# A change to a kernel

A Trainium2 kernel in Tile for eight cores. Each change is traced through the code before it is run; then its result is given, and at the end why.

## The inputs

From the reference program:

~~~python
D_MODEL = 1024
BATCH = 1
SEQ = 256
DEPTH = 1
N_HEADS = 8
HEAD_DIM = 64
ATTN_WIDTH = N_HEADS * HEAD_DIM
MOBA_BLOCK = 256
MOBA_TOPK = 3
Q_CHUNK = 64
NUM_BUCKETS = 32
MAX_DISTANCE = 128
POOL_WINDOWS = (2, 4, 8, 16)
POOL_GROUPS = 4
POOL_GROUP_DIM = 128
POOL_WIDTH = POOL_GROUPS * POOL_GROUP_DIM
N_BRANCHES = 2
IN_COLS = 3 * ATTN_WIDTH + POOL_WIDTH + N_BRANCHES * D_MODEL
N_EXPERTS = 32
TOP_K = 4
D_EXPERT = D_MODEL
SWIGLU_LIMIT = 7.0
SWIGLU_ALPHA = 1.702
EXPERT_BLOCK = 128
PLE_DIM = 256
RMS_EPS = 1e-6
kernel_name = "hybrid_moba_pool_moe_block"
_drawn_inputs = setup_float32
def setup_float32(seed: int = 0) -> dict:
    key = jax.random.key(0)
    ks = jax.random.split(key, 24)
    def nrm(k, shape, scale):
        return jax.random.normal(k, shape, jnp.float32) * scale
    D, E, F = D_MODEL, N_EXPERTS, D_EXPERT
    return {
        "x": nrm(ks[0], (BATCH, SEQ, D), 1.0),
        "p": nrm(ks[1], (DEPTH, BATCH, SEQ, PLE_DIM), 1.0),
        "rel_bias": nrm(ks[2], (NUM_BUCKETS, N_HEADS), 0.5),
        "norm_mix_g": 1.0 + nrm(ks[3], (DEPTH, D), 0.05),
        "w_in": nrm(ks[4], (DEPTH, D, IN_COLS), D ** -0.5),
        "pool_w": nrm(ks[5], (DEPTH, POOL_GROUPS, POOL_GROUP_DIM, POOL_GROUP_DIM), POOL_GROUP_DIM ** -0.5),
        "pool_scale": 1.0 + nrm(ks[6], (DEPTH, POOL_WIDTH), 0.1),
        "w_o_attn": nrm(ks[7], (DEPTH, ATTN_WIDTH, D), ATTN_WIDTH ** -0.5),
        "w_o_pool": nrm(ks[8], (DEPTH, POOL_WIDTH, D), POOL_WIDTH ** -0.5),
        "w_out": nrm(ks[9], (DEPTH, D, D), D ** -0.5),
        "norm_ffn_g": 1.0 + nrm(ks[10], (DEPTH, D), 0.05),
        "router_w": nrm(ks[11], (DEPTH, D, E), D ** -0.5),
        "router_b": nrm(ks[12], (DEPTH, E), 0.01),
        "w_gate_up": nrm(ks[13], (DEPTH, E, D, 2 * F), D ** -0.5),
        "b_gate_up": nrm(ks[14], (DEPTH, E, 2 * F), 0.02),
        "w_down": nrm(ks[15], (DEPTH, E, F, D), F ** -0.5),
        "b_down": nrm(ks[16], (DEPTH, E, D), 0.02),
        "norm_ple_g": 1.0 + nrm(ks[17], (DEPTH, D), 0.05),
        "w_ple_gate": nrm(ks[18], (DEPTH, D, D), D ** -0.5),
        "w_ple_proj": nrm(ks[19], (DEPTH, PLE_DIM, D), PLE_DIM ** -0.5),
        "norm_final_g": 1.0 + nrm(ks[20], (D,), 0.05),
    }
def setup_float32(seed=0):
    import zlib
    import numpy as np
    out = dict(_drawn_inputs(seed))
    spreads = {}
    factors = {'router_b': 2.729, 'b_gate_up': 6.04, 'b_down': 6.945, 'norm_ple_g': 7.255}
    for name, (base, spread) in spreads.items():
        noise = np.random.default_rng([zlib.crc32(name.encode()), seed]).standard_normal(out[name].shape)
        drawn = base * np.exp(spread * noise) if base else spread * noise
        out[name] = __import__('jax').numpy.asarray(drawn.astype(out[name].dtype))
    for name, factor in factors.items():
        out[name] = (out[name] * factor).astype(out[name].dtype)
    return out
def setup_inputs():
    return {k: jnp.asarray(v).astype(jnp.bfloat16) for k, v in setup_float32(0).items()}
~~~

## The kernel

This version passes the check below.

~~~python
import numpy as np
import concourse.bass as bass
from concourse import mybir
F32 = mybir.dt.float32
BF = mybir.dt.bfloat16
H16 = mybir.dt.float16
ALU = mybir.AluOpType
ACT = mybir.ActivationFunctionType
AX = mybir.AxisListType
AXES = ("core_a", "core_b", "hbm")
GROUPS = [list(range(8))]
EPS = 1e-6
def input_shard_spec():
    return {
        "w_in": (None, None, AXES),
        "rel_bias": (None, AXES),
        "w_gate_up": (None, AXES, None, None),
        "b_gate_up": (None, AXES, None),
        "w_down": (None, AXES, None, None),
        "b_down": (None, AXES, None),
    }
def _bucket_onehot():
    n = np.arange(256)
    large = 16 + (np.log(np.maximum(n, 1).astype(np.float32) / 16) / np.log(8.0) * 16).astype(np.int32)
    bucket = np.where(n < 16, n, np.minimum(large, 31))
    oh = np.zeros((33, 512), np.float32)
    for j in range(255):
        oh[32, j] = 1.0
    for j in range(255, 511):
        oh[bucket[j - 255], j] = 1.0
    oh[32, 511] = 1.0
    return oh
def _pool_tables():
    tabs = np.zeros((8, 128, 3, 128), np.float32)
    for d in range(8):
        w = (2, 4, 8, 16)[d // 2]
        a = np.zeros((256, 256), np.float32)
        for t in range(256):
            a[t, max(0, t + 1 - w):t + 1] = 1.0 / min(t + 1, w)
            a[t, t] -= 1.0
        at = a.T
        tabs[d, :, 0] = at[0:128, 0:128]
        tabs[d, :, 1] = at[0:128, 128:256]
        tabs[d, :, 2] = at[128:256, 128:256]
    return tabs
def kernel(tc, ins, outs):
    with (
        tc.sbuf_pool(name="main", bufs=1) as sb,
        tc.sbuf_pool(name="wts", bufs=31) as wpool,
        tc.sbuf_pool(name="work", bufs=2) as work,
        tc.psum_pool(name="ps", bufs=8) as psum,
        tc.tile_pool(name="dr", bufs=1, space=bass.MemoryType.DRAM) as dram,
    ):
        with tc.manual_schedule(engines={mybir.EngineType.PE, mybir.EngineType.DVE, mybir.EngineType.Activation, mybir.EngineType.SP}):
            _body(tc, ins, outs, sb, wpool, work, psum, dram)
def _body(tc, ins, outs, sb, wpool, work, psum, dram):
    nc = tc.nc
    V, S, G, T, SP = nc.vector, nc.scalar, nc.gpsimd, nc.tensor, nc.sync
    import ml_dtypes
    bf16 = ml_dtypes.bfloat16
    id_dram = nc.inline_tensor(np.eye(128).astype(bf16), name="identity")
    oh_dram = nc.inline_tensor(_bucket_onehot().astype(bf16), name="bucket_onehot")
    pool_dram = nc.inline_tensor(_pool_tables().reshape(8 * 128, 384).astype(np.float16), name="pool_tables")
    def ps(shape, dt=F32):
        return psum.tile(shape, dt, tag="b", name="b")
    pid = nc.partition_id()
    idb = sb.tile([128, 128], BF, name="idb")
    S.dma_start(out=idb[:], in_=id_dram[:, :])
    xt = sb.tile([128, 2, 1024], BF, tag="t3", name="xt")
    xv = ins["x"][0].rearrange("(a p) c -> p a c", p=128)
    for a in range(2):
        SP.dma_start(out=xt[:, a, :], in_=xv[:, a, :])
    gv = sb.tile([28, 128], BF, name="gv")
    S.dma_start(out=gv[0:8, :], in_=ins["norm_mix_g"][0].rearrange("(k p) -> k p", p=128))
    S.dma_start(out=gv[8:16, :], in_=ins["norm_ple_g"][0].rearrange("(k p) -> k p", p=128))
    S.dma_start(out=gv[16:24, :], in_=ins["norm_ffn_g"][0].rearrange("(k p) -> k p", p=128))
    S.dma_start(out=gv[24:28, :], in_=ins["pool_scale"][0].rearrange("(k p) -> k p", p=128))
    rb = sb.tile([33, 1], BF, name="rb")
    V.memset(rb[32:33, :], -1.0e30)
    S.dma_start(out=rb[0:32, :], in_=ins["rel_bias"][:, :])
    S.preload_act_table_set("natural_log_exp_and_others")
    stream = []
    def bulk(out, in_):
        i = SP.dma_start(out=out, in_=in_)
        if len(stream) >= 3:
            tc.add_manual_dep(i.ins, stream[-3].ins.name, mybir.DependencyInfo(mybir.DependencyClass.Sync, mybir.DependencyReason.DATA), reason="limit bulk loads in flight")
        stream.append(i)
    oh = sb.tile([33, 512], BF, name="oh")
    SP.dma_start(out=oh[:], in_=oh_dram[:, :])
    wv = ins["w_in"][0].rearrange("(k p) c -> p k c", p=128)
    win = []
    for h in range(2):
        t = wpool.tile([128, 4, 512], BF, tag="w", name="w")
        for k in range(2):
            SP.dma_start(out=t[:, 2 * k:2 * k + 2, :], in_=wv[:, 4 * h + 2 * k:4 * h + 2 * k + 2, :])
        win.append(t)
    gu_w, dn_w = {}, {}
    def gu_pieces():
        for P in range(2):
            for n in range(4):
                for kh in range(2):
                    for e in range(2):
                        t = wpool.tile([128, 4, 512], BF, tag="w", name="w")
                        src = ins["w_gate_up"][0, 2 * P + e].rearrange("(k p) f -> p k f", p=128)
                        bulk(t[:], src[:, 4 * kh:4 * kh + 4, 512 * n:512 * n + 512])
                        gu_w[P, n, e, kh] = t
                        yield
    gu_it = gu_pieces()
    def more(n=1):
        for _ in range(n):
            next(gu_it)
    ones32 = sb.tile([128, 1], F32, name="ones32")
    V.memset(ones32[:], 1.0)
    oneb = sb.tile([128, 128], BF, name="oneb")
    V.memset(oneb[:], 1.0)
    epst = sb.tile([128, 1], F32, name="epst")
    V.memset(epst[:], EPS)
    upb = sb.tile([128, 128], BF, name="upb")
    G.affine_select(out=upb[:], in_=oneb[:], pattern=[[1, 128]], compare_op=ALU.is_gt, fill=0.0, base=0, channel_multiplier=-1)
    iota = sb.tile([128, 64], F32, name="iota")
    G.iota(iota[:], pattern=[[1, 64]], base=0, channel_multiplier=0, allow_small_or_imprecise_dtypes=True)
    id32 = sb.tile([128, 128], F32, name="id32")
    idh = sb.tile([128, 128], H16, name="idh")
    q32 = sb.tile([128, 4, 32], F32, name="q32")
    ea = sb.tile([128, 2, 32], BF, name="ea")
    sel = sb.tile([128, 8, 64], BF, name="sel")
    def rsqrt_mean(out, ssum, n):
        S.activation(out, ssum, ACT.Ln, bias=epst[0:n, :], scale=1.0 / 1024)
        S.activation(out, out, ACT.Exp, scale=-0.5)
    hankel_d = dram.tile([1, 512], BF, name="hankel_d")
    bvec = sb.tile([1, 512], BF, name="bvec")
    more()
    pt = sb.tile([128, 3, 128], H16, name="pt")
    SP.dma_start(out=pt[:].rearrange("p a b -> p (a b)"), in_=pool_dram[bass.ds(pid * 128, 128), :])
    more()
    tps = []
    for k2 in range(4):
        tp = ps([128, 2, 256], BF)
        for kk in range(2):
            for a in range(2):
                T.transpose(tp[:, kk, 128 * a:128 * a + 128], xt[:, a, 128 * (2 * k2 + kk):128 * (2 * k2 + kk) + 128], idb[:])
        tps.append(tp)
    gT = sb.tile([128, 28], F32, name="gT")
    gps = ps([128, 28], BF)
    T.transpose(gps[:], gv[:], idb[0:28, 0:28])
    V.tensor_copy(gT[:], gps[:])
    bps = ps([1, 512])
    T.matmul(bps[:], lhsT=rb[:], rhs=oh[:], start=True, stop=True)
    xT = sb.tile([128, 8, 256], H16, tag="t4", name="xT")
    for k2 in range(4):
        if k2 % 2 == 0:
            V.tensor_tensor(out=xT[:, 2 * k2:2 * k2 + 2, :], in0=tps[k2][:], in1=gT[:, 2 * k2:2 * k2 + 2].unsqueeze(2).to_broadcast([128, 2, 256]), op=ALU.mult)
        else:
            for kk in range(2):
                S.activation(xT[:, 2 * k2 + kk, :], tps[k2][:, kk, :], ACT.Copy, scale=gT[:, 2 * k2 + kk:2 * k2 + kk + 1])
    V.tensor_copy(bvec[:], bps[:])
    V.tensor_copy(idh[:], idb[:])
    V.tensor_copy(id32[:], idb[:])
    ssq = sb.tile([128, 2], F32, name="ssq")
    rst = sb.tile([128, 2], F32, name="rst")
    junk = sb.tile([128, 2, 1024], BF, tag="t1", name="junk")
    for a in range(2):
        S.activation(junk[:, a, :], xt[:, a, :], ACT.Square, accum_out=ssq[:, a:a + 1])
    rsqrt_mean(rst[:], ssq[:], 128)
    SP.dma_start(out=hankel_d[:, :], in_=bvec[:])
    more(2)
    hk = sb.tile([128, 2, 256], BF, name="hk")
    hd = hankel_d[:, :]
    SP.dma_start(out=hk[:], in_=bass.AP(hd.tensor, hd.offset, [[1, 128], [128, 2], [1, 256]]))
    more()
    woa = sb.tile([64, 8, 2, 64], BF, name="woa")
    wop = sb.tile([128, 4, 2, 64], BF, name="wop")
    for h in range(2):
        SP.dma_start(out=woa[:, :, h, :], in_=ins["w_o_attn"][0].rearrange("(k p) (h c) -> p k h c", p=64, h=2)[:, :, h, bass.ds(pid * 64, 64)])
        more()
        SP.dma_start(out=wop[:, :, h, :], in_=ins["w_o_pool"][0].rearrange("(k p) (h c) -> p k h c", p=128, h=2)[:, :, h, bass.ds(pid * 64, 64)])
        more()
    pw = sb.tile([128, 4, 2, 128], BF, name="pw")
    SP.dma_start(out=pw[64:128], in_=ins["pool_w"][0].rearrange("g (j p) d -> p g j d", p=64))
    more()
    wout = sb.tile([128, 1024], BF, name="wout")
    for h in range(2):
        SP.dma_start(out=wout[64 * h:64 * h + 64, :], in_=ins["w_out"][0, 512 * h:512 * h + 512, :][bass.ds(pid * 64, 64), :])
        more()
    xo = sb.tile([128, 256], BF, name="xo")
    pown = sb.tile([32, 256], BF, name="pown")
    pov = ins["p"][0, 0].rearrange("(a r) c -> a r c", a=2)
    for q in range(4):
        for a in range(2):
            SP.dma_start(out=xo[32 * q + 16 * a:32 * q + 16 * a + 16, :],
                         in_=ins["x"][0, 128 * a:128 * a + 128, 256 * q:256 * q + 256][bass.ds(pid * 16, 16), :])
        more()
    rw = sb.tile([128, 8, 32], BF, name="rw")
    SP.dma_start(out=rw[:], in_=ins["router_w"][0].rearrange("(k p) e -> p k e", p=128))
    gffn = sb.tile([128, 256], BF, name="gffn")
    gfin = sb.tile([128, 256], BF, name="gfin")
    gf = ins["norm_ffn_g"][0, :]
    SP.dma_start(out=gffn[:], in_=bass.AP(gf.tensor, gf.offset, [[256, 4], [0, 32], [1, 256]]))
    rbias = sb.tile([32, 32], BF, name="rbias")
    SP.dma_start(out=rbias[:], in_=ins["router_b"][0:1, :].to_broadcast([32, 32]))
    more()
    bgu = sb.tile([128, 2048], BF, name="bgu")
    G.memset(bgu[:], 0.0)
    SP.dma_start(out=bgu[0:4, :], in_=ins["b_gate_up"][0])
    SP.dma_start(out=bgu[4:8, 0:1024], in_=ins["b_down"][0])
    more()
    gf = ins["norm_final_g"][:]
    SP.dma_start(out=gfin[:], in_=bass.AP(gf.tensor, gf.offset, [[256, 4], [0, 32], [1, 256]]))
    for a in range(2):
        SP.dma_start(out=pown[16 * a:16 * a + 16, :], in_=pov[a][bass.ds(pid * 16, 16), :])
    for _ in gu_it:
        pass
    wproj = sb.tile([128, 2, 1024], BF, name="wproj")
    wpg = {}
    def load_wpg(i):
        wpg[i] = wpool.tile([128, 2, 1024], BF, tag="w", name="w")
        bulk(wpg[i][:], ins["w_ple_gate"][0].rearrange("(k p) f -> p k f", p=128)[:, 2 * i:2 * i + 2, :])
    for q in range(4):
        for P in range(2):
            for e in range(2):
                t = wpool.tile([128, 8, 256], BF, tag="w", name="w")
                src = ins["w_down"][0, 2 * P + e].rearrange("(k p) f -> p k f", p=128)
                last = (q, P, e) == (3, 1, 1)
                for ks in (slice(0, 4), slice(4, 8)) if last else (slice(0, 8),):
                    bulk(t[:, ks], src[:, ks, 256 * q:256 * q + 256])
                dn_w[q, P, e] = t
        if q == 2:
            load_wpg(0)
    for i in range(1, 4):
        load_wpg(i)
    for k in range(2):
        bulk(wproj[:, k, :], ins["w_ple_proj"][0][128 * k:128 * k + 128, :])
    pj = sb.tile([128, 2, 512], H16, tag="t5", name="pj")
    pps = [ps([128, 512]) for a in range(2)]
    for k in range(8):
        for a in range(2):
            T.matmul(pps[a][:], lhsT=xT[:, k, 128 * a:128 * a + 128], rhs=win[k // 4][:, k % 4, :], start=(k == 0), stop=(k == 7))
    S.activation(pj[:, 0, :], pps[0][:], ACT.Copy, scale=rst[:, 0:1])
    V.tensor_scalar(out=pj[:, 1, :], in0=pps[1][:], scalar1=rst[:, 1:2], scalar2=None, op0=ALU.mult)
    rc = sb.tile([128, 8, 2, 64], H16, name="rc")
    with tc.collective(replica_groups=GROUPS, shared_outs=[rc[:]], sems=1) as cc:
        (sem,) = cc.sems
        cc.remote_dma_broadcast_einops(rc[:], pj[:], remote_sem=sem, rearrange="R p a (S c) -> S p R a c")
        cc.wait_inc(sem, 16, acquire=[rc[:]])
    r32 = sb.tile([128, 32], F32, name="r32")
    V.tensor_reduce(out=r32[:], in_=idb[:].rearrange("p (r j) -> p j r", r=4), axis=AX.X, op=ALU.add)
    V.tensor_copy(q32[:], r32[:].unsqueeze(1).to_broadcast([128, 4, 32]))
    V.memset(ea[:], 0.0)
    r16 = sb.tile([128, 16], F32, name="r16")
    V.tensor_reduce(out=r16[:], in_=idb[:].rearrange("p (r j) -> p j r", r=8), axis=AX.X, op=ALU.add)
    for a in range(2):
        V.tensor_copy(ea[:, a, 16 * a:16 * a + 16], r16[:])
    V.tensor_copy(sel[:], idb[:, 0:8].unsqueeze(2).to_broadcast([128, 8, 64]))
    qk = sb.tile([64, 2, 256], H16, name="qk")
    qkp = ps([64, 2, 256], H16)
    for r in range(2):
        for a in range(2):
            T.transpose(qkp[:, r, 128 * a:128 * a + 128], rc[:, r, a, :], idh[:])
    V.tensor_copy(qk[:], qkp[:])
    sp_ = ps([128, 2, 256])
    for a in range(2):
        T.matmul(sp_[:, a, :], lhsT=qk[:, 0, 128 * a:128 * a + 128], rhs=qk[:, 1, :], start=True, stop=True)
    sc = sb.tile([128, 2, 256], F32, tag="t6", name="sc")
    V.scalar_tensor_tensor(out=sc[:], in0=sp_[:], scalar=0.125, in1=hk[:, :, ::-1], op0=ALU.mult, op1=ALU.add)
    mx = sb.tile([128, 2], F32, name="mx")
    V.tensor_reduce(out=mx[:], in_=sc[:], axis=AX.X, op=ALU.max, negate=True)
    pr = sb.tile([128, 2, 256], H16, name="pr")
    sm = sb.tile([128, 2], F32, name="sm")
    for a in range(2):
        S.activation(pr[:, a, :], sc[:, a, :], ACT.Exp, bias=mx[:, a:a + 1], accum_out=sm[:, a:a + 1])
    rs = sb.tile([128, 2], F32, name="rs")
    V.reciprocal(rs[:], sm[:])
    for a in range(2):
        V.tensor_scalar(out=pr[:, a, :], in0=pr[:, a, :], scalar1=rs[:, a:a + 1], scalar2=None, op0=ALU.mult)
    ptp = ps([128, 3, 128], H16)
    for i, (a, kt) in enumerate(((0, 0), (1, 0), (1, 1))):
        T.transpose(ptp[:, i, :], pr[:, a, 128 * kt:128 * kt + 128], idh[:])
    pT = sb.tile([128, 3, 128], H16, name="pT")
    V.tensor_copy(pT[:], ptp[:])
    ap_ = ps([128, 256])
    T.matmul(ap_[0:64, 0:128], lhsT=rc[:, 2, 0, :], rhs=pT[:, 0, :], start=True, stop=True)
    T.matmul(ap_[0:64, 128:256], lhsT=rc[:, 2, 0, :], rhs=pT[:, 1, :], start=True, stop=False)
    T.matmul(ap_[0:64, 128:256], lhsT=rc[:, 2, 1, :], rhs=pT[:, 2, :], start=False, stop=True)
    T.matmul(ap_[64:128, 0:128], lhsT=rc[:, 3, 0, :], rhs=pt[:, 0, :], start=True, stop=True)
    T.matmul(ap_[64:128, 128:256], lhsT=rc[:, 3, 0, :], rhs=pt[:, 1, :], start=True, stop=False)
    T.matmul(ap_[64:128, 128:256], lhsT=rc[:, 3, 1, :], rhs=pt[:, 2, :], start=False, stop=True)
    am = sb.tile([128, 256], H16, name="am")
    V.tensor_copy(am[:], ap_[:])
    ag = sb.tile([128, 8, 256], H16, tag="t1", name="ag")
    with tc.collective(replica_groups=GROUPS, shared_outs=[ag[:]], sems=1) as cc:
        (sem,) = cc.sems
        cc.remote_dma_broadcast_einops(ag[:], am[:], remote_sem=sem, repeat="R p f -> S p R f")
        cc.wait_inc(sem, 16, acquire=[ag[:]])
    sg = sb.tile([128, 2, 256], F32, tag="t7", name="sg")
    for b in range(2):
        gp = ps([128, 256], H16)
        for h in range(2):
            for a in range(2):
                T.transpose(gp[64 * h:64 * h + 64, 128 * a:128 * a + 128], rc[:, 4 + 2 * b + h, a, :], idh[:])
        S.activation(sg[:, b, :], gp[:], ACT.Exp, scale=-1.0)
    S.activation(sg[:], sg[:], ACT.Ln, bias=ones32[:, 0:1])
    S.activation(sg[:], sg[:], ACT.Exp, scale=-1.0)
    pl = sb.tile([128, 4, 256], H16, tag="t5", name="pl")
    for g2 in range(2):
        plp = ps([128, 2, 256])
        for gg in range(2):
            g = 2 * g2 + gg
            for j in range(2):
                T.matmul(plp[:, gg, :], lhsT=pw[64:128, g, j, :], rhs=ag[64:128, 2 * g + j, :], start=(j == 0), stop=(j == 1))
        V.tensor_tensor(out=pl[:, 2 * g2:2 * g2 + 2, :], in0=plp[:], in1=gT[:, 24 + 2 * g2:26 + 2 * g2].unsqueeze(2).to_broadcast([128, 2, 256]), op=ALU.mult)
    oa = ps([128, 256])
    for r in range(8):
        T.matmul(oa[:], lhsT=woa[:, r].rearrange("p h c -> p (h c)"), rhs=ag[0:64, r, :], start=(r == 0), stop=(r == 7))
    op = ps([128, 256])
    for g in range(4):
        T.matmul(op[:], lhsT=wop[:, g].rearrange("p h c -> p (h c)"), rhs=pl[:, g, :], start=(g == 0), stop=(g == 3))
    m0 = sb.tile([128, 256], F32, name="m0")
    V.tensor_tensor(out=m0[:], in0=oa[:], in1=sg[:, 0, :], op=ALU.mult)
    m1 = sb.tile([128, 256], F32, name="m1")
    V.tensor_tensor(out=m1[:], in0=op[:], in1=sg[:, 1, :], op=ALU.mult)
    mT = sb.tile([128, 256], H16, name="mT")
    V.tensor_tensor(out=mT[:], in0=m0[:], in1=m1[:], op=ALU.add)
    x2p = sb.tile([128, 2, 1024], H16, tag="t3", name="x2p")
    for a in range(2):
        for n in range(2):
            xp = ps([128, 512])
            T.matmul(xp[:], lhsT=mT[:, 128 * a:128 * a + 128], rhs=wout[:, 512 * n:512 * n + 512], start=True, stop=True)
            if n == 0:
                V.tensor_copy(x2p[:, a, 512 * n:512 * n + 512], xp[:])
            else:
                S.activation(x2p[:, a, 512 * n:512 * n + 512], xp[:], ACT.Copy)
    rwf = sb.tile([128, 8, 32], F32, name="rwf")
    V.tensor_tensor(out=rwf[:], in0=rw[:], in1=gT[:, 16:24].unsqueeze(2).to_broadcast([128, 8, 32]), op=ALU.mult)
    rx = sb.tile([128, 4, 2, 256], H16, tag="t2", name="rx")
    with tc.collective(replica_groups=GROUPS, shared_outs=[rx[:]], sems=1) as cc:
        (sem,) = cc.sems
        for q in range(4):
            cc.remote_dma_broadcast_einops(rx[:, q], x2p[:, :, 256 * q:256 * q + 256], remote_sem=sem, rearrange="R (S j) a c -> S (R j) a c")
        cc.wait_inc(sem, 64, acquire=[rx[:]])
    x2s = ps([128, 256])
    for a in range(2):
        for q in range(4):
            T.matmul(x2s[32 * q:32 * q + 32, :], lhsT=ea[:, a, :], rhs=rx[:, q, a, :], start=(a == 0), stop=(a == 1), skip_group_check=True, tile_position=(0, 32 * q))
    x2 = sb.tile([128, 256], F32, name="x2")
    V.tensor_tensor(out=x2[:], in0=x2s[:], in1=xo[:], op=ALU.add)
    def own_rstd(src, nm):
        j2 = work.tile([128, 256], BF, name="j2")
        s1 = sb.tile([128, 1], F32, name="s1" + nm)
        S.activation(j2[:], src, ACT.Square, accum_out=s1[:])
        sp2 = ps([128, 1])
        T.matmul(sp2[:], lhsT=q32[:].rearrange("p a b -> p (a b)"), rhs=s1[:], start=True, stop=True)
        r1 = sb.tile([128, 1], F32, name="r1" + nm)
        rsqrt_mean(r1[:], sp2[:], 128)
        return r1
    r2 = own_rstd(x2[:], "ffn")
    hf = sb.tile([128, 256], BF, name="hf")
    V.scalar_tensor_tensor(out=hf[:], in0=x2[:], scalar=r2[:], in1=gffn[:], op0=ALU.mult, op1=ALU.mult)
    xTp = ps([128, 2, 128])
    for h in range(2):
        T.transpose(xTp[:, h, :], x2[:, 128 * h:128 * h + 128], id32[:])
    x2T = sb.tile([128, 2, 128], F32, name="x2T")
    V.tensor_copy(x2T[:], xTp[:])
    lp = ps([32, 32])
    for q in range(4):
        for h in range(2):
            T.matmul(lp[:], lhsT=x2T[:, h, 32 * q:32 * q + 32], rhs=rwf[:, 2 * q + h, :], start=(q + h == 0), stop=(q == 3 and h == 1))
    lg = sb.tile([32, 32], F32, name="lg")
    V.scalar_tensor_tensor(out=lg[:], in0=lp[:], scalar=r2[0:32, :], in1=rbias[:], op0=ALU.mult, op1=ALU.add)
    t8 = sb.tile([32, 8], F32, name="t8")
    V.max(out=t8[:], in_=lg[:])
    i8 = sb.tile([32, 8], mybir.dt.uint32, name="i8")
    V.max_index(out=i8[:], in_max=t8[:], in_values=lg[:])
    i8f = sb.tile([32, 8], F32, name="i8f")
    V.tensor_copy(i8f[:], i8[:])
    nm = sb.tile([32, 1], F32, name="nm")
    V.tensor_scalar(out=nm[:], in0=t8[:, 0:1], scalar1=-1.0, scalar2=None, op0=ALU.mult)
    eg = sb.tile([32, 4], F32, name="eg")
    es = sb.tile([32, 1], F32, name="es")
    S.activation(eg[:], t8[:, 0:4], ACT.Exp, bias=nm[:], accum_out=es[:])
    S.preload_act_table_set("silu_and_others")
    er = sb.tile([32, 1], F32, name="er")
    V.reciprocal(er[:], es[:])
    V.tensor_scalar(out=eg[:], in0=eg[:], scalar1=er[:], scalar2=None, op0=ALU.mult)
    wr = sb.tile([32, 32], F32, name="wr")
    for i in range(4):
        if i == 0:
            V.tensor_scalar(out=wr[:], in0=iota[0:32, 0:32], scalar1=i8f[:, 0:1], scalar2=eg[:, 0:1], op0=ALU.is_equal, op1=ALU.mult)
        else:
            wt_ = work.tile([32, 32], F32, name="wt_")
            V.tensor_scalar(out=wt_[:], in0=iota[0:32, 0:32], scalar1=i8f[:, i:i + 1], scalar2=eg[:, i:i + 1], op0=ALU.is_equal, op1=ALU.mult)
            V.tensor_tensor(out=wr[:], in0=wr[:], in1=wt_[:], op=ALU.add)
    hfa = sb.tile([128, 2, 1024], BF, tag="t1", name="hfa")
    wra = sb.tile([128, 2, 32], F32, name="wra")
    with tc.collective(replica_groups=GROUPS, shared_outs=[hfa[:], wra[:]], sems=1) as cc:
        (sem,) = cc.sems
        for q in range(4):
            cc.remote_dma_broadcast_einops(hfa[:, :, 256 * q:256 * q + 256], hf[32 * q:32 * q + 32, :], remote_sem=sem, repeat="R (a j) c -> S (R j) a c", sizes={"a": 2})
        cc.remote_dma_broadcast_einops(wra[:], wr[:], remote_sem=sem, repeat="R (a j) c -> S (R j) a c", sizes={"a": 2})
        cc.wait_inc(sem, 80, acquire=[hfa[:], wra[:]])
    vpid = V.partition_id()
    wl = sb.tile([128, 2, 4], F32, name="wl")
    V.tensor_copy(wl[:], wra[:, :, bass.ds(vpid * 4, 4)])
    mk = sb.tile([128, 2, 4], BF, name="mk")
    V.tensor_scalar(out=mk[:], in0=wl[:], scalar1=0.0, scalar2=None, op0=ALU.is_gt)
    cp = ps([128, 2, 4])
    T.matmul(cp[:, 0, :], lhsT=upb[:], rhs=mk[:, 0, :], start=True, stop=True)
    T.matmul(cp[:, 1, :], lhsT=oneb[:], rhs=mk[:, 0, :], start=True, stop=False)
    T.matmul(cp[:, 1, :], lhsT=upb[:], rhs=mk[:, 1, :], start=False, stop=True)
    pos = sb.tile([128, 2, 4], F32, name="pos")
    big = sb.tile([128, 2, 4], F32, name="big")
    V.tensor_scalar(out=big[:], in0=mk[:], scalar1=-1000.0, scalar2=1000.0, op0=ALU.mult, op1=ALU.add)
    V.tensor_tensor(out=pos[:], in0=cp[:], in1=big[:], op=ALU.add)
    one = sb.tile([128, 2, 4, 64], BF, name="one")
    onw = sb.tile([128, 2, 4, 64], BF, name="onw")
    for a in range(2):
        V.tensor_tensor(out=one[:, a], in0=iota[:].unsqueeze(1).to_broadcast([128, 4, 64]), in1=pos[:, a].unsqueeze(2).to_broadcast([128, 4, 64]), op=ALU.is_equal)
        V.tensor_tensor(out=onw[:, a], in0=one[:, a], in1=wl[:, a].unsqueeze(2).to_broadcast([128, 4, 64]), op=ALU.mult)
    hg = sb.tile([128, 8, 256], BF, tag="t4", name="hg")
    for k2 in range(4):
        gp2 = ps([128, 2, 256])
        for kk in range(2):
            for a in range(2):
                T.matmul(gp2[:, kk, :], lhsT=hfa[:, a, 128 * (2 * k2 + kk):128 * (2 * k2 + kk) + 128], rhs=one[:, a].rearrange("p e s -> p (e s)"), start=(a == 0), stop=(a == 1))
        if k2 % 2 == 0:
            V.tensor_copy(hg[:, 2 * k2:2 * k2 + 2, :], gp2[:])
        else:
            S.activation(hg[:, 2 * k2:2 * k2 + 2, :], gp2[:], ACT.Copy)
    cw = sb.tile([128, 2, 256], BF, name="cw")
    cwp = ps([128, 2, 256], BF)
    for P in range(2):
        for a in range(2):
            T.transpose(cwp[:, P, 128 * a:128 * a + 128], onw[:, a, 2 * P:2 * P + 2, :].rearrange("p e s -> p (e s)"), idb[:])
    V.tensor_copy(cw[:], cwp[:])
    hT = {}
    for P in range(2):
        hT[P] = sb.tile([128, 8, 128], BF, tag=f"t{6 + P}", name=f"hT{P}")
    def gate_up(P, n):
        gu = ps([128, 512])
        for k in range(9):
            for e in range(2):
                ge = 2 * P + e
                o = gu[64 * e:64 * e + 64, :]
                if k < 8:
                    T.matmul(o, lhsT=hg[:, k, 64 * ge:64 * ge + 64], rhs=gu_w[P, n, e, k // 4][:, k % 4, :], start=(k == 0), stop=False, skip_group_check=True)
                else:
                    T.matmul(o, lhsT=sel[:, ge, :], rhs=bgu[:, 512 * n:512 * n + 512], start=False, stop=True, skip_group_check=True)
        gl = work.tile([128, 256], F32, name="gl")
        V.tensor_scalar(out=gl[:], in0=gu[:, 0::2], scalar1=7.0, scalar2=None, op0=ALU.min)
        ln = work.tile([128, 256], F32, name="ln")
        V.tensor_scalar(out=ln[:], in0=gu[:, 1::2], scalar1=1.0, scalar2=8.0, op0=ALU.add, op1=ALU.min)
        si = work.tile([128, 256], F32, name="si")
        S.activation(si[:], gl[:], ACT.Silu, scale=1.702)
        hd_ = work.tile([128, 256], BF, name="hd_")
        V.scalar_tensor_tensor(out=hd_[:], in0=ln[:], scalar=-6.0, in1=si[:], op0=ALU.max, op1=ALU.mult)
        return hd_
    def hidden_T(P, n, hd_):
        htp = ps([128, 2, 128], BF)
        for i in range(2):
            T.transpose(htp[:, i, :], hd_[:, 128 * i:128 * i + 128], idb[:])
        S.activation(hT[P][:, 2 * n:2 * n + 2, :], htp[:], ACT.Copy, scale=1.0 / 1.702)
    prev = None
    for P in range(2):
        for n in range(4):
            hd_ = gate_up(P, n)
            if prev is not None:
                hidden_T(*prev)
            prev = (P, n, hd_)
    def down(q, P, paired):
        yp = ps([128, 256])
        def mm(e, k):
            o = yp[64 * e:64 * e + 64, :]
            if k == 0:
                T.matmul(o, lhsT=sel[:, 4 + 2 * P + e, :], rhs=bgu[:, 256 * q:256 * q + 256], start=True, stop=False, skip_group_check=True)
            else:
                T.matmul(o, lhsT=hT[P][:, k - 1, 64 * e:64 * e + 64], rhs=dn_w[q, P, e][:, k - 1, :], start=False, stop=(k == 8), skip_group_check=True)
        order = [(e, k) for k in range(9) for e in range(2)] if paired else [(e, k) for e in range(2) for k in range(9)]
        for e, k in order:
            mm(e, k)
        yb = work.tile([128, 256], BF, tag=f"yb{P}", name="yb")
        V.tensor_copy(yb[:], yp[:])
        return yb
    mo = sb.tile([128, 4, 2, 256], BF, tag="t3", name="mo")
    rm = [sb.tile([128, 2, 256], BF, name=f"rm{q}") for q in range(4)]
    def combine(q, yb):
        cb = [ps([128, 256]) for a in range(2)]
        for P in range(2):
            for a in range(2):
                T.matmul(cb[a][:], lhsT=cw[:, P, 128 * a:128 * a + 128], rhs=yb[P][:], start=(P == 0), stop=(P == 1))
        V.tensor_copy(mo[:, q, 0], cb[0][:])
        S.activation(mo[:, q, 1], cb[1][:], ACT.Copy)
    def own_scale(s1, nm):
        sp2 = ps([128, 1])
        T.matmul(sp2[:], lhsT=q32[:].rearrange("p a b -> p (a b)"), rhs=s1[:], start=True, stop=True)
        r1 = sb.tile([128, 1], F32, name="r1" + nm)
        rsqrt_mean(r1[:], sp2[:], 128)
        return r1
    x3 = sb.tile([128, 256], F32, name="x3")
    hpT = sb.tile([128, 4, 2, 32], BF, name="hpT")
    s3 = sb.tile([128, 1], F32, name="s3")
    j3 = sb.tile([128, 256], BF, name="j3")
    ple = {}
    def ple_quarter(q):
        if q == 0:
            ple["gz"] = ps([128, 256])
        qs = slice(32 * q, 32 * q + 32)
        xs = ps([128, 256])
        for a in range(2):
            T.matmul(xs[qs, :], lhsT=ea[:, a, :], rhs=rm[q][:, a, :], start=(a == 0), stop=(a == 1), skip_group_check=True, tile_position=(0, 32 * q))
        V.tensor_tensor(out=x3[qs, :], in0=xs[qs, :], in1=x2[qs, :], op=ALU.add)
        S.activation(j3[qs, :], x3[qs, :], ACT.Square, accum_out=s3[qs, :])
        hpp = ps([128, 2, 32])
        for h in range(2):
            T.transpose(hpp[:, h, :], x3[qs, 128 * h:128 * h + 128], id32[qs, qs])
        V.tensor_tensor(out=hpT[:, q], in0=hpp[:], in1=gneg[:, 2 * q:2 * q + 2].unsqueeze(2).to_broadcast([128, 2, 32]), op=ALU.mult)
        if q == 3:
            ple["r3"] = own_scale(s3, "ple")
        for h in range(2):
            for n in range(4):
                T.matmul(ple["gz"][32 * n:32 * n + 32, :], lhsT=hpT[:, q, h, :], rhs=wpg[q][:, h, 256 * n:256 * n + 256], start=(q + h == 0), stop=(q == 3 and h == 1), skip_group_check=True, tile_position=(0, 32 * n))
    with tc.collective(replica_groups=GROUPS, shared_outs=[r[:] for r in rm], sems=4) as cc:
        def send(q):
            cc.remote_dma_broadcast_einops(rm[q][:], mo[:, q], remote_sem=cc.sems[q], rearrange="R (S j) a c -> S (R j) a c")
        def recv(q):
            cc.wait_inc(cc.sems[q], 16, acquire=[rm[q][:]])
        y0 = down(0, 0, True)
        hidden_T(*prev)
        ybs = {0: y0, 1: down(0, 1, True)}
        S.preload_act_table_set("natural_log_exp_and_others")
        gneg = sb.tile([128, 8], F32, name="gneg")
        V.tensor_scalar(out=gneg[:], in0=gT[:, 8:16], scalar1=-1.0, scalar2=None, op0=ALU.mult)
        pTp = ps([128, 2, 32], BF)
        for k in range(2):
            T.transpose(pTp[:, k, :], pown[:, 128 * k:128 * k + 128], idb[0:32, 0:32])
        poT = sb.tile([128, 2, 32], BF, name="poT")
        V.tensor_copy(poT[:], pTp[:])
        for q in range(1, 4):
            y0 = down(q, 0, True)
            combine(q - 1, ybs)
            send(q - 1)
            recv(q - 1)
            if q >= 2:
                ple_quarter(q - 2)
            ybs = {0: y0, 1: down(q, 1, q < 3)}
        combine(3, ybs)
        send(3)
        recv(3)
        ple_quarter(2)
    ple_quarter(3)
    sgz = sb.tile([128, 256], F32, name="sgz")
    S.activation(sgz[:], ple["gz"][:], ACT.Exp, scale=ple["r3"][:])
    S.activation(sgz[:], sgz[:], ACT.Ln, bias=ones32[:, 0:1])
    S.activation(sgz[:], sgz[:], ACT.Exp, scale=-1.0)
    ppp = ps([128, 256])
    for k in range(2):
        for n in range(4):
            T.matmul(ppp[32 * n:32 * n + 32, :], lhsT=poT[:, k, :], rhs=wproj[:, k, 256 * n:256 * n + 256], start=(k == 0), stop=(k == 1), skip_group_check=True, tile_position=(0, 32 * n))
    x4 = sb.tile([128, 256], F32, name="x4")
    V.tensor_tensor(out=x4[:], in0=ppp[:], in1=sgz[:], op=ALU.mult)
    V.tensor_tensor(out=x4[:], in0=x4[:], in1=x3[:], op=ALU.add)
    s4 = sb.tile([128, 1], F32, name="s4")
    S.activation(j3[:], x4[:], ACT.Square, accum_out=s4[:])
    fo = sb.tile([128, 256], BF, name="fo")
    V.tensor_tensor(out=fo[:], in0=x4[:], in1=gfin[:], op=ALU.mult)
    r4 = own_scale(s4, "fin")
    fa = sb.tile([128, 2, 1024], BF, tag="t2", name="fa")
    ra = sb.tile([128, 2, 1], F32, name="ra")
    with tc.collective(replica_groups=GROUPS, shared_outs=[fa[:], ra[:]], sems=2) as cc:
        for q in range(4):
            cc.remote_dma_broadcast_einops(fa[:, :, 256 * q:256 * q + 256], fo[32 * q:32 * q + 32, :], remote_sem=cc.sems[0], repeat="R (a j) c -> S (R j) a c", sizes={"a": 2})
        cc.remote_dma_broadcast_einops(ra[:], r4[0:32, :], remote_sem=cc.sems[1], repeat="R (a j) c -> S (R j) a c", sizes={"a": 2})
        cc.wait_inc(cc.sems[0], 64, acquire=[fa[:]])
        cc.wait_inc(cc.sems[1], 16, acquire=[ra[:]])
    fs = sb.tile([128, 2, 1024], BF, tag="t4", name="fs")
    ov = outs[0][0].rearrange("(a p) c -> p a c", p=128)
    V.tensor_scalar(out=fs[:, 0, :], in0=fa[:, 0, :], scalar1=ra[:, 0, :], scalar2=None, op0=ALU.mult)
    SP.dma_start(out=ov[:, 0, :], in_=fs[:, 0, :])
    S.activation(fs[:, 1, :], fa[:, 1, :], ACT.Copy, scale=ra[:, 1, :])
    S.dma_start(out=ov[:, 1, :], in_=fs[:, 1, :])
~~~

## The check

Each version is built for the chip and then run in the instruction-level simulator with its race detector on. The run must end, and the outputs must be finite and agree with the reference within bounds. A version can fail by a data race, a semaphore race, a deadlock, NaN or inf, wrong values, a read of memory that it has not written, or a refusal by the build. The simulator fills memory that was never written with NaN and refuses most reads of bytes that still belong to an earlier tile. Tile gives a tile its slot at its first write; tiles of one tag take their slots in the order in which the code first writes them, while other ready work may be reordered; a deadlock over slots is found when the kernel is built.

## Change 1, to the kernel above

~~~diff
--- before.py
+++ after.py
@@ -10,6 +10,7 @@
 AXES = ("core_a", "core_b", "hbm")
 GROUPS = [list(range(8))]
 EPS = 1e-6
+CAP = 64
 def input_shard_spec():
     return {
         "w_in": (None, None, AXES),
@@ -46,7 +47,7 @@
 def kernel(tc, ins, outs):
     with (
         tc.sbuf_pool(name="main", bufs=1) as sb,
-        tc.sbuf_pool(name="wts", bufs=31) as wpool,
+        tc.sbuf_pool(name="wts", bufs=30) as wpool,
         tc.sbuf_pool(name="work", bufs=2) as work,
         tc.psum_pool(name="ps", bufs=8) as psum,
         tc.tile_pool(name="dr", bufs=1, space=bass.MemoryType.DRAM) as dram,
@@ -117,6 +118,8 @@
     V.memset(epst[:], EPS)
     upb = sb.tile([128, 128], BF, name="upb")
     G.affine_select(out=upb[:], in_=oneb[:], pattern=[[1, 128]], compare_op=ALU.is_gt, fill=0.0, base=0, channel_multiplier=-1)
+    acc = sb.tile([128, 2, 1024], BF, name="acc")
+    G.memset(acc[:], 0.0)
     iota = sb.tile([128, 64], F32, name="iota")
     G.iota(iota[:], pattern=[[1, 64]], base=0, channel_multiplier=0, allow_small_or_imprecise_dtypes=True)
     id32 = sb.tile([128, 128], F32, name="id32")
@@ -406,6 +409,10 @@
     T.matmul(cp[:, 0, :], lhsT=upb[:], rhs=mk[:, 0, :], start=True, stop=True)
     T.matmul(cp[:, 1, :], lhsT=oneb[:], rhs=mk[:, 0, :], start=True, stop=False)
     T.matmul(cp[:, 1, :], lhsT=upb[:], rhs=mk[:, 1, :], start=False, stop=True)
+    cnp = ps([128, 4])
+    for a in range(2):
+        T.matmul(cnp[:], lhsT=oneb[:], rhs=mk[:, a, :], start=(a == 0), stop=(a == 1))
+    cnt = sb.tile([1, 5], mybir.dt.int32, name="cnt")
     pos = sb.tile([128, 2, 4], F32, name="pos")
     big = sb.tile([128, 2, 4], F32, name="big")
     V.tensor_scalar(out=big[:], in0=mk[:], scalar1=-1000.0, scalar2=1000.0, op0=ALU.mult, op1=ALU.add)
@@ -415,6 +422,8 @@
     for a in range(2):
         V.tensor_tensor(out=one[:, a], in0=iota[:].unsqueeze(1).to_broadcast([128, 4, 64]), in1=pos[:, a].unsqueeze(2).to_broadcast([128, 4, 64]), op=ALU.is_equal)
         V.tensor_tensor(out=onw[:, a], in0=one[:, a], in1=wl[:, a].unsqueeze(2).to_broadcast([128, 4, 64]), op=ALU.mult)
+    V.tensor_copy(cnt[:, 0:4], cnp[0:1, :])
+    V.tensor_reduce(out=cnt[:, 4:5], in_=cnp[0:1, :], axis=AX.X, op=ALU.max)
     hg = sb.tile([128, 8, 256], BF, tag="t4", name="hg")
     for k2 in range(4):
         gp2 = ps([128, 2, 256])
@@ -434,6 +443,16 @@
     hT = {}
     for P in range(2):
         hT[P] = sb.tile([128, 8, 128], BF, tag=f"t{6 + P}", name=f"hT{P}")
+    def swiglu(gu, m):
+        gl = work.tile([128, 256], F32, name="gl")
+        V.tensor_scalar(out=gl[0:m, :], in0=gu[0:m, 0::2], scalar1=7.0, scalar2=None, op0=ALU.min)
+        ln = work.tile([128, 256], F32, name="ln")
+        V.tensor_scalar(out=ln[0:m, :], in0=gu[0:m, 1::2], scalar1=1.0, scalar2=8.0, op0=ALU.add, op1=ALU.min)
+        si = work.tile([128, 256], F32, name="si")
+        S.activation(si[0:m, :], gl[0:m, :], ACT.Silu, scale=1.702)
+        hd_ = work.tile([128, 256], BF, name="hd_")
+        V.scalar_tensor_tensor(out=hd_[0:m, :], in0=ln[0:m, :], scalar=-6.0, in1=si[0:m, :], op0=ALU.max, op1=ALU.mult)
+        return hd_
     def gate_up(P, n):
         gu = ps([128, 512])
         for k in range(9):
@@ -444,15 +463,7 @@
                     T.matmul(o, lhsT=hg[:, k, 64 * ge:64 * ge + 64], rhs=gu_w[P, n, e, k // 4][:, k % 4, :], start=(k == 0), stop=False, skip_group_check=True)
                 else:
                     T.matmul(o, lhsT=sel[:, ge, :], rhs=bgu[:, 512 * n:512 * n + 512], start=False, stop=True, skip_group_check=True)
-        gl = work.tile([128, 256], F32, name="gl")
-        V.tensor_scalar(out=gl[:], in0=gu[:, 0::2], scalar1=7.0, scalar2=None, op0=ALU.min)
-        ln = work.tile([128, 256], F32, name="ln")
-        V.tensor_scalar(out=ln[:], in0=gu[:, 1::2], scalar1=1.0, scalar2=8.0, op0=ALU.add, op1=ALU.min)
-        si = work.tile([128, 256], F32, name="si")
-        S.activation(si[:], gl[:], ACT.Silu, scale=1.702)
-        hd_ = work.tile([128, 256], BF, name="hd_")
-        V.scalar_tensor_tensor(out=hd_[:], in0=ln[:], scalar=-6.0, in1=si[:], op0=ALU.max, op1=ALU.mult)
-        return hd_
+        return swiglu(gu, 128)
     def hidden_T(P, n, hd_):
         htp = ps([128, 2, 128], BF)
         for i in range(2):
@@ -483,9 +494,11 @@
     rm = [sb.tile([128, 2, 256], BF, name=f"rm{q}") for q in range(4)]
     def combine(q, yb):
         cb = [ps([128, 256]) for a in range(2)]
+        for a in range(2):
+            T.matmul(cb[a][:], lhsT=idb[:], rhs=acc[:, a, 256 * q:256 * q + 256], start=True, stop=False)
         for P in range(2):
             for a in range(2):
-                T.matmul(cb[a][:], lhsT=cw[:, P, 128 * a:128 * a + 128], rhs=yb[P][:], start=(P == 0), stop=(P == 1))
+                T.matmul(cb[a][:], lhsT=cw[:, P, 128 * a:128 * a + 128], rhs=yb[P][:], start=False, stop=(P == 1))
         V.tensor_copy(mo[:, q, 0], cb[0][:])
         S.activation(mo[:, q, 1], cb[1][:], ACT.Copy)
     def own_scale(s1, nm):
@@ -517,13 +530,72 @@
         for h in range(2):
             for n in range(4):
                 T.matmul(ple["gz"][32 * n:32 * n + 32, :], lhsT=hpT[:, q, h, :], rhs=wpg[q][:, h, 256 * n:256 * n + 256], start=(q + h == 0), stop=(q == 3 and h == 1), skip_group_check=True, tile_position=(0, 32 * n))
+    def overflow(e, wa, wb, hx, cx):
+        hTx = hx[:].rearrange("p a b -> p (a b)")[:, 0:1536].rearrange("p (k s) -> p k s", k=8)
+        cwx = cx[:].rearrange("p a b -> p (a b)")[:, 0:512].rearrange("p (m t) -> p m t", m=2)
+        ybx = cx[:].rearrange("p a b -> p (a b)")[:, 512:1024].rearrange("p (m t) -> p m t", m=2)
+        sizes = ((0, 128), (128, 64))
+        for b in range(3):
+            pb = work.tile([128, 2, 1], F32, name="pb")
+            V.tensor_scalar(out=pb[:], in0=pos[:, :, e:e + 1], scalar1=-float(CAP + 64 * b), scalar2=None, op0=ALU.add)
+            for a in range(2):
+                V.tensor_scalar(out=one[:, a, b, :], in0=iota[:], scalar1=pb[:, a, :], scalar2=None, op0=ALU.is_equal)
+                V.tensor_scalar(out=onw[:, a, b, :], in0=one[:, a, b, :], scalar1=wl[:, a, e:e + 1], scalar2=None, op0=ALU.mult)
+        for k in range(8):
+            gx = ps([128, 192])
+            for a in range(2):
+                T.matmul(gx[:], lhsT=hfa[:, a, 128 * k:128 * k + 128], rhs=one[:, a, 0:3].rearrange("p e s -> p (e s)"), start=(a == 0), stop=(a == 1))
+            V.tensor_copy(hg[:, k, 0:192], gx[:])
+        for i, (o, m) in enumerate(sizes):
+            cp2 = ps([128, 256], BF)
+            for a in range(2):
+                T.transpose(cp2[0:m, 128 * a:128 * a + 128], onw[:, a].rearrange("p e s -> p (e s)")[:, o:o + m], idb[:])
+            V.tensor_copy(cwx[0:m, i, :], cp2[0:m, :])
+        srcu = ins["w_gate_up"][0, e].rearrange("(k p) f -> p k f", p=128)
+        for n in range(4):
+            for h, t in enumerate((wa, wb)):
+                G.dma_start(out=t[:], in_=srcu[:, 4 * h:4 * h + 4, 512 * n:512 * n + 512])
+            for o, m in sizes:
+                gu = ps([128, 512])
+                for j in range(0, m, 64):
+                    T.matmul(gu[j:j + 64, :], lhsT=sel[:, e, :], rhs=bgu[:, 512 * n:512 * n + 512], start=True, stop=False, skip_group_check=True)
+                for k in range(8):
+                    T.matmul(gu[0:m, :], lhsT=hg[:, k, o:o + m], rhs=(wa, wb)[k // 4][:, k % 4, :], start=False, stop=(k == 7), skip_group_check=True)
+                hd_ = swiglu(gu, m)
+                htp = ps([128, 2, 128], BF)
+                for i in range(2):
+                    T.transpose(htp[:, i, 0:m], hd_[0:m, 128 * i:128 * i + 128], idb[0:m, 0:m])
+                S.activation(hTx[:, 2 * n:2 * n + 2, o:o + m], htp[:, :, 0:m], ACT.Copy, scale=1.0 / 1.702)
+        srcd = ins["w_down"][0, e].rearrange("(k p) f -> p k f", p=128)
+        for q in range(4):
+            t = (wa, wb)[q % 2][:].rearrange("p a b -> p (a b)").rearrange("p (k f) -> p k f", k=8)
+            G.dma_start(out=t, in_=srcd[:, :, 256 * q:256 * q + 256])
+            for i, (o, m) in enumerate(sizes):
+                yp = ps([128, 256])
+                for j in range(0, m, 64):
+                    T.matmul(yp[j:j + 64, :], lhsT=sel[:, 4 + e, :], rhs=bgu[:, 256 * q:256 * q + 256], start=True, stop=False, skip_group_check=True)
+                for k in range(8):
+                    T.matmul(yp[0:m, :], lhsT=hTx[:, k, o:o + m], rhs=t[:, k, :], start=False, stop=(k == 7), skip_group_check=True)
+                V.tensor_copy(ybx[0:m, i, :], yp[0:m, :])
+            for a in range(2):
+                cb = ps([128, 256])
+                for i, (o, m) in enumerate(sizes):
+                    T.matmul(cb[:], lhsT=cwx[0:m, i, 128 * a:128 * a + 128], rhs=ybx[0:m, i, :], start=(i == 0), stop=(i == 1))
+                V.tensor_tensor(out=acc[:, a, 256 * q:256 * q + 256], in0=cb[:], in1=acc[:, a, 256 * q:256 * q + 256], op=ALU.add)
+    hidden_T(*prev)
+    most = nc.values_load(cnt[0:1, 4:5], min_val=0, max_val=256)
+    with tc.If(most > CAP):
+        spare = [wpool.tile([128, 4, 512], BF, tag="w", name="w") for _ in range(4)]
+        for e in range(4):
+            have = nc.values_load(cnt[0:1, e:e + 1], min_val=0, max_val=256)
+            with tc.If(have > CAP):
+                overflow(e, *spare)
     with tc.collective(replica_groups=GROUPS, shared_outs=[r[:] for r in rm], sems=4) as cc:
         def send(q):
             cc.remote_dma_broadcast_einops(rm[q][:], mo[:, q], remote_sem=cc.sems[q], rearrange="R (S j) a c -> S (R j) a c")
         def recv(q):
             cc.wait_inc(cc.sems[q], 16, acquire=[rm[q][:]])
         y0 = down(0, 0, True)
-        hidden_T(*prev)
         ybs = {0: y0, 1: down(0, 1, True)}
         S.preload_act_table_set("natural_log_exp_and_others")
         gneg = sb.tile([128, 8], F32, name="gneg")
~~~

### Trace

1. Hunks in order.
 - `CAP = 64` is added.
 - The "wts" pool goes from 31 to 30 slots of 4096 bytes.
 - `acc` [128,2,1024] BF is added, with a GpSimd memset.
 - `cnp` PSUM [128,4], its two matmuls, and `cnt` [1,5] int32 are added.
 - Two DVE writes fill `cnt`.
 - `swiglu(gu, m)` is factored out of `gate_up`.
 - `combine` opens each group with an identity matmul of `acc`.
 - `overflow` is added, and two levels of `tc.If` with four `spare` tiles of tag "w".
 - `hidden_T(*prev)` moves ahead of `down(0, 0, True)`.

2. Slots of tag "w". First writes in code order: 2 `win`, 32 gate/up, then 16 `dn_w` and 4 `wpg`, 54 in all, then the spares. With 30 slots, `win` and 28 gate/up pieces fill the pool. Pieces 29 and 30 take the slots that the projection frees. Pieces 31 and 32 wait for `gate_up(0, 0)`. Could that close a cycle on SP? `more()` runs 1+1+2+1+4+1+2+4+1+1 = 18 times, so 14 pieces remain for `for _ in gu_it`, which stands after the loads of `bgu`, `gfin` and `pown`. Everything `gate_up(0, 0)` needs is therefore loaded before SP can stall at piece 31. Pieces 31 and 32 belong to (1, 3), used seven groups later. No cycle.

3. Later loads and spares. The 20 down and gate tiles take slots of finished gate/up tiles; none needs `down` to run. At the `If` all eight `gate_up` calls stand earlier, so at most 20 tiles are still needed and 20+4 = 24 fits in 30. First writes inside are `cx`, `wa`, `wb`, `hx`; each gets a slot without a `down` release. The `bulk` limit names only earlier SP loads and is not touched by the GpSimd loads.

4. Space in bytes per partition, small tiles rounded to 32. "wts": 30×4096 = 122880. "main": shared tags t1–t4 16384, t5–t7 6144; `acc`, `bgu`, `wproj` and the four `rm` 16384; `woa`, `pw`, `wout`, `rc` 8192. Those make 47104. All the other main tiles, `idb` through `ra` with `cnt` at 32, come to 30208, giving 77312. "work": `j2` 1024, `wt_` 256, `gl`/`ln`/`si` 6144, `hd_` 1024, `yb` 2048, `pb` 64: 10560. Total 210752. The Trainium skill's SBUF page gives about 208 KiB usable, so about 2,000 remain. The growth is only 96, because `acc` equals the removed slot.

5. `cnt`. Ones in `oneb` times the 0/1 `mk` over both halves leave each expert's token count in every row of `cnp`. `V.tensor_copy(cnt[:, 0:4], cnp[0:1, :])` and the max into `cnt[:, 4:5]` cover all five elements before either `values_load`. DVE reads PSUM legally, with one PSUM input, and writes a four-byte dtype to SBUF. Could the int32 output trip a low-precision check? A max accumulates nothing, and counts up to 256 are exact in fp32 and int32. The printed lines show no refusal. The range 0..256 holds every value.

6. PSUM rotation. `cnp` is one more tile of tag "b", written after `cp` and read on DVE after `one`/`onw`. DVE reaches those reads before its first `hg` copy, and PE can run ahead into the other banks. Neither `one` nor `onw` depends on a later PE result. No wait turns back on itself.

7. `swiglu(gu, 128)`: the slices `0:m` are the full tile, and the same four work tags and instructions remain. `hidden_T(*prev)` now precedes `down(0, 0, True)`. It reads the last `hd_` and writes `hT[1]` columns 6:8; `down(0, 0, ...)` reads only `hT[0]`, `down(0, 1, ...)` follows. The move brings the read nearer its producer; the rotating `hd_` slot is still held. `overflow` then allocates `hd_` after that read.

8. `combine`. `lhsT=idb[:], rhs=acc[...]` is 128×128 by 128×256, both bf16. It opens a group over the same 128 partitions and 256 columns that the `cw` matmuls then add to with `start=False`. Each `cb[a]` is its own bank, so the interleaving of a=0 and a=1 cannot clear the other's bits: per the Trainium skill's PSUM page, a first matmul clears its bank on the quadrants it writes. `acc` is zeroed by `G.memset(acc[:], 0.0)`, unconditional and over all elements. Is it NaN if the branch is skipped? No, that memset closes it; the sum then equals the former one.

9. Is the branch taken? 256 tokens × 4 choices / 32 experts average 32 per expert. The former code drops positions from 64 on and passed, so counts above 64 are unlikely, though not excluded. Counts differ per core; nothing inside the branch is a collective, so divergence leaves no peer waiting.

10. If it is taken. Blocks 0, 1, 2 use offsets 64, 128, 192 against `iota` 0..63, covering positions 64..255. Unselected tokens carry `pos` of at least 1000, hence at least 808 after the offset: no match. `one[:, a, 0:3]` gives 192 columns; `hg[:, k, 0:192]` is in shape. `hTx` is 8×192 = 1536 of 2048 elements; `cwx` and `ybx` take disjoint 512s of `cx`. For m=128 the bias matmuls open partitions 0:64 and 64:128 in separate quadrants, then the 128-row matmuls add; for m=64 only 0:64. The K=64 `cwx[0:64, 1]` and `ybx[0:64, 1]` are both written. `acc` adds one PSUM and one SBUF operand. `hg` and `onw` were last needed by `gate_up` and `cw`, and `one` by the matmuls that fill `hg`, all earlier, and their rewriting is a tracked WAR. Rows `sel[:, e]` and `sel[:, 4 + e]` select the gate/up and down biases. Values agree with the reference on this path.

11. Engines around the branch. The reloading of `wa`/`wb` against PE reads, and the GpSimd loads themselves, carry dependencies on whole tiles that Tile tracks. SP's weight loads all precede the `If` in its order, so its branch does not hold back a load. Whether `tc.If` inside the manual schedule emits cleanly rests on the builder, and the deciding lines are left out; nothing printed speaks against it.

12. Weighing. No fault was followed to an end. The riskiest new access is the read of `acc` in `combine` after a possibly skipped branch; the memset closes it. The spare slots are next, closed by the 24-of-30 count. What remains uncertain is conditional code under a manual schedule and the int32 max. The forecast is a pass.

Verdict before the run: it passes the check (chance of passing: 73 in 100).

### Result

The version passed the check.

## Why change 1 passed

A near version deadlocked:

~~~text
concourse.bass_interp.DeadlockException: Deadlock detected!
Tile w_921 (needed by I-902, BassTileConditionalBlock from kernel.py::588) is waiting for a slot of tag 'w' (without tag= or offset=, a tile's tag is its name) of pool 'wts' (bufs=30); only 20 of that tag's slots are held (by w_306, w_308, w_310, w_312, w_314, w_316, w_318, w_320, w_322, w_324, w_326, w_328, w_330, w_332, w_334, w_336, w_338, w_341, w_343, w_345), but this control-flow block can't start until as many are free as its body uses.
If the tiles on a line above must be live at the same time, raise bufs= for their tag or give some of them another tag.
[cut]
~~~

From that version to this one:

~~~diff
--- before.py
+++ after.py
@@ -531,6 +531,5 @@
             for n in range(4):
                 T.matmul(ple["gz"][32 * n:32 * n + 32, :], lhsT=hpT[:, q, h, :], rhs=wpg[q][:, h, 256 * n:256 * n + 256], start=(q + h == 0), stop=(q == 3 and h == 1), skip_group_check=True, tile_position=(0, 32 * n))
-    def overflow(e):
-        wa, wb, hx, cx = (wpool.tile([128, 4, 512], BF, tag="w", name="w") for _ in range(4))
+    def overflow(e, wa, wb, hx, cx):
         hTx = hx[:].rearrange("p a b -> p (a b)")[:, 0:1536].rearrange("p (k s) -> p k s", k=8)
         cwx = cx[:].rearrange("p a b -> p (a b)")[:, 0:512].rearrange("p (m t) -> p m t", m=2)
@@ -587,8 +586,9 @@
     most = nc.values_load(cnt[0:1, 4:5], min_val=0, max_val=256)
     with tc.If(most > CAP):
+        spare = [wpool.tile([128, 4, 512], BF, tag="w", name="w") for _ in range(4)]
         for e in range(4):
             have = nc.values_load(cnt[0:1, e:e + 1], min_val=0, max_val=256)
             with tc.If(have > CAP):
-                overflow(e)
+                overflow(e, *spare)
     with tc.collective(replica_groups=GROUPS, shared_outs=[r[:] for r in rm], sems=4) as cc:
         def send(q):
~~~

The place most likely to break is the slot demand of the conditional block on tag "w". The message states the rule: a control-flow block "can't start until as many are free as its body uses". So the count that matters is how many tag-"w" tiles the body of the block uses, here the ones that it creates.

Here `spare = [wpool.tile(...) for _ in range(4)]` stands once inside `with tc.If(most > CAP):`, and `overflow(e, *spare)` reuses those tiles for all four experts. The body uses 4. The message's 20 held slots (16 `dn_w` and 4 `wpg` tiles by count) leave 10 of 30 free, so the block can start.

In the near version each `overflow(e)` made its own four tiles, and the Python loop traces it four times: 16 tiles in the body. Only 10 slots were free. The 20 holders are read by `down` and `ple_quarter`, which stand after the block, so likely they could not be released before it. The message shows the wait on `w_921` and the 20 holders.

The other risk, a read of `acc` that a skipped branch has left unwritten, is closed by the unconditional `G.memset(acc[:], 0.0)`, which makes the opening matmul in `combine` add zero.

On a chip. No chip run of this version is shown, and a pass in the simulator leaves that open.

The trace in hindsight. The forecast was right. Step 3 decided it: "20+4 = 24 fits in 30" holds, and the message's 20 held slots match its count. Its sentence "each gets a slot without a `down` release" reaches the right result, but checks slots at first writes, whereas the message says that the block waits for all its body's slots at once; 4 against 10 free satisfies that too.

Step 4 holds: its items recount to 122880 + 77312 + 10560 = 210752 bytes, and the pass agrees that the space suffices.

The pass also settles the doubts of steps 5 and 11: the int32 max and `tc.If` under the manual schedule build. Step 9 leaves open whether the branch ran; its values in step 10 are not shown by the message.

To carry over. When tiles of a rotating tag are created inside a conditional block while other tiles of that tag, whose readers all stand after the block, hold slots, count every tile of that tag that its unrolled body uses, and compare that with the slots left free.
